# A change to a kernel

A Trainium2 kernel in raw Bass. Each change is traced through the code before it is run; then its result is given, and at the end why.

## The inputs

From the reference program:

~~~python
D_MODEL = 2048
BATCH = 1
SEQ = 256
DEPTH = 1
DEC_BATCH = 8
DEC_SEQ = 4
PAST_LEN = 2048
PAGE_SIZE = 128
MIX_A = D_MODEL // 2
MIX_B = D_MODEL - MIX_A
A_HEAD = 64
A_HEADS = MIX_A // A_HEAD
A_DECAY_RANK = 64
A_ICL_RANK = 64
A_GATE_RANK = 128
A_GN_EPS = A_HEAD * 1e-5
B_HEADS = 4
B_DV = MIX_B // B_HEADS
B_DQK = B_DV // 2
B_CONV = 4
B_CHUNK = 64
PEER_HEADS = 8
PEER_NKEYS = 128
PEER_NEXP = PEER_NKEYS * PEER_NKEYS
PEER_DKEY = 256
PEER_TOPK = 16
PEER_BLOCK = 128
NORM_EPS = 1e-6
A_SHIFT_COLS = 3 * MIX_A + A_DECAY_RANK + A_ICL_RANK + A_GATE_RANK
B_QK_COLS = 2 * B_HEADS * B_DQK
B_REST_COLS = 2 * MIX_B + 2 * B_HEADS
N_IN = A_SHIFT_COLS + B_QK_COLS + B_REST_COLS
A_SPLITS = (MIX_A, 2 * MIX_A, 3 * MIX_A, 3 * MIX_A + A_DECAY_RANK, 3 * MIX_A + A_DECAY_RANK + A_ICL_RANK)
B_SPLITS = (MIX_B, 2 * MIX_B, 2 * MIX_B + B_HEADS)
kernel_name = 'hybrid_rwkv7_mlstm_peer_step'
~~~

The reference program's inputs, by name, type and shape:

~~~text
x_prompt: float32 [1, 256, 2048]
x_sample: float32 [8, 4, 2048]
c_prompt: float32 [1, 2048]
c_sample: float32 [8, 2048]
state_rwkv_shift: float32 [1, 8, 3328]
state_rwkv_wkv: float32 [1, 8, 16, 64, 64]
state_mlstm_conv: float32 [1, 8, 3, 1024]
state_mlstm_C: float32 [1, 8, 4, 128, 256]
state_mlstm_n: float32 [1, 8, 4, 128]
state_mlstm_m: float32 [1, 8, 4]
w_ada: float32 [1, 2048, 12288]
b_ada: float32 [1, 12288]
norm_mix_g: float32 [1, 2048]
w_in: float32 [1, 2048, 6408]
a_mu: float32 [1, 3328]
a_w0: float32 [1, 1024]
a_w2: float32 [1, 64, 1024]
a_a0: float32 [1, 1024]
a_a2: float32 [1, 64, 1024]
a_g2: float32 [1, 128, 1024]
a_kk: float32 [1, 1024]
a_ka: float32 [1, 1024]
a_rk: float32 [1, 16, 64]
a_lnw: float32 [1, 1024]
a_lnb: float32 [1, 1024]
b_conv_w: float32 [1, 4, 1024]
b_conv_b: float32 [1, 1024]
b_ig_bias: float32 [1, 4]
b_fg_bias: float32 [1, 4]
b_norm_g: float32 [1, 1024]
w_out: float32 [1, 2048, 2048]
norm_ffn_g: float32 [1, 2048]
peer_wq: float32 [1, 2048, 2048]
peer_keys: float32 [1, 2, 8, 128, 128]
peer_u: float32 [1, 16384, 2048]
peer_v: float32 [1, 16384, 2048]
w_ada_final: float32 [2048, 4096]
b_ada_final: float32 [4096]
norm_final_g: float32 [2048]
~~~

## The kernel

This version passes the check below. Parts that the changes do not touch are left out, as marked.

~~~python
import math
from contextlib import ExitStack
import numpy as np
import concourse.bass as bass
from concourse import mybir
F32 = mybir.dt.float32
F32R = mybir.dt.float32r
U32 = mybir.dt.uint32
ALU = mybir.AluOpType
ACT = mybir.ActivationFunctionType
AX = mybir.AxisListType
P = 128
D = 2048
KT = D // P
TP, NB, TS = 256, 8, 4
SM = NB * TS
N = TP + SM
NS = NB + 1
MIX = D // 2
MT = MIX // P
AH, AHD = 16, 64
SHIFT = 3 * MIX + 256
AT = SHIFT // P
BH, DQK, DV = 4, 128, 256
CONV = 4
L = 64
CH = TP // L
PAIRS = CH // 2
HG = 8
PH, NK, TOPK = 8, 128, 16
NEG = -3.0e38
def columns(sizes):
    at, out = 0, {}
# ... lines 34 to 38 left out
LEVELS = 6
# ... lines 40 to 42 left out
PRM, PRM_N = columns([
# ... lines 44 to 49 left out
M_MODS = M_CST0 + CST0_N
# ... lines 51 to 55 left out
AUX, AUX_N = columns([("n0", NB * BH), ("m0", NB), ("conv", MT * NB * 3), ("shift", AT * NB), ("wg", KT * 36),
                      ("w2", MIX), ("a2", MIX), ("g2", MIX)])
M_AUX = M_SILC + KT * 32
M_ADAS = M_AUX + (AUX_N + 7) // 8 * 8
M_YMIX = M_ADAS + D
M_H = M_YMIX + KT * N
M_Q = M_H + KT * N
QUARTER = NK // 4
# ... lines 64 to 66 left out
M_ACTS = M_H2HI + KT * N
M_VACT = M_ACTS + 2 * QUARTER * N
M_PICKT = M_VACT + 8 * N
M_X1 = 45200
# ... lines 71 to 76 left out
M_TMP = M_HOT + 3 * HOT_TOKENS * 2 * NK
# ... lines 78 to 84 left out
        at, n = cols[name]
# ... lines 86 to 115 left out
    at, n = CST1["sel"]
# ... lines 117 to 133 left out
    def link(self, ins):
        self.n = self.n + 1
        ins.then_inc(self.sem, 1)
        self.eng.wait_ge(self.sem, self.n)
def build(nc, T):
    ctx = ExitStack()
    with ctx:
        kept = ctx.enter_context(nc.sbuf_tensor("kept", [P, M_BASE], F32))
        staged = ctx.enter_context(nc.sbuf_tensor("staged", [P, ARENA - M_BASE], F32))
        ps = [ctx.enter_context(nc.psum_tensor(f"bank{i}", [P, 512], F32)) for i in range(8)]
        sems = {}
        def S(name):
            if name not in sems:
                sems[name] = ctx.enter_context(nc.semaphore(name))
            return sems[name]
# ... lines 149 to 157 left out
        def cst1(name, *dims, rows=P):
            return words(M_CST1 + CST1[name][0], *(dims or (CST1[name][1],)), rows=rows)
        def prm(name, i=None, n=1, rows=P, first=0):
            at, size = PRM[name]
            return words(M_PRM + at + (i or 0), n if i is not None else size, rows=rows, first=first)
        def aux(name, *dims, rows=P):
            return words(M_AUX + AUX[name][0], *(dims or (AUX[name][1],)), rows=rows)
        def over(v, axis, n):
            v = v.unsqueeze(axis)
            return v.broadcast_to([n if i == axis else d for i, d in enumerate(v.shape)])
        ident, ones, iota = cst0("ident"), cst0("ones"), cst0("iota")
        blk = cst1("blk")
        mods = words(M_MODS, 8, KT, NS)
        SH_A, SC_A, G_A, SH_C, SC_C, G_C, SH_F, SC_F = range(8)
# ... lines 172 to 175 left out
        ymix = words(M_YMIX, KT, N)
# ... lines 177 to 221 left out
        hh = words(M_AUX + AUX["wg"][0], 2, N)
# ... lines 223 to 232 left out
        low = words(za + 2 * MT * N, 2, N)
        ar = words(M_Q, MT, 2, N)
        b0 = M_Q + 2 * MT * N
        B = words(b0, MT, N)
# ... lines 237 to 246 left out
        HW = AH * AHD
        G = words(m1, AH, 5, L)
        m2 = m1 + 5 * AH * L
# ... lines 250 to 266 left out
        HS = AH * SM // 4
        wkv_s = words(M_H, MT, NB, AHD)
        armz = words(m1, 2, MT, NB, SM)
        s0 = m1 + 2 * MT * NB * SM
        Btok_s, ktok_s2, vtok_s2 = (words(s0 + e * 256, 4, AHD) for e in range(3))
        W_s = words(s0 + 768, 2, 2, AHD)
        assert s0 + 1024 <= m2
        vm, SAm = words(m2, 4, NB, AHD), words(m2 + 2 * HW, 4, NB, AHD)
        G_s = words(M_AUX + AUX["a2"][0], 2, 2, 2, 2 * SM)
        Ti_s, Tt_s, X_s, mk_s = (words(M_AUX + AUX["a2"][0] + 4 * HS + e * HS, 4, SM) for e in range(4))
        SA_s = words(M_AUX + AUX["w2"][0], 4, AHD)
        Yt = words(M_AUX + AUX["w2"][0] + 256, 2, 2, AHD)
        h2 = words(M_H2, KT, N)
        x1 = words(M_X1, KT, N)
# ... lines 281 to 286 left out
        x1sq = words(m4, KT, N)
        rms2 = words(m4 + KT * N, 2, N)
# ... lines 289 to 292 left out
        m_hi_out = (b0 + MT * N + 7) // 8 * 8
        assert m4 + 3 * N <= m_hi_out and m_hi_out + D <= gain2_at
        m_yhi = (m4 + KT * N + 2 * N + KT * NS + SM + 7) // 8 * 8
# ... lines 296 to 317 left out
        xo = x1
        ysq = words(M_ACTS, KT, N)
        yn = words(M_ACTS + KT * N, KT, N)
        rms3 = words(M_ACTS + 2 * KT * N, 2, N)
        gain3 = words(M_ACTS + 2 * KT * N + 2 * N, KT, NS)
        xs3 = words(M_TMP, SM)
        base = nc.lookup_mloc(kept).addr
        assert nc.lookup_mloc(staged).addr == base + 4 * M_BASE
        def parts(name, at, *dims):
            t = nc.alloc_sbuf_tensor_at(name, [P, math.prod(dims)], F32R, offset=base + 4 * at)[:, :]
            if len(dims) > 1:
                names = "abcd"[:len(dims)]
                t = t.rearrange(f"p ({' '.join(names)}) -> p {' '.join(names)}", **dict(zip(names[1:], dims[1:])))
            return t
        ring_lo = parts("ring_lo", M_RING, RING_SLOTS, D)
        hi_front = [parts("hi_front0", q5, D), parts("hi_front1", M_ADAS, D)]
        hi_peer = parts("hi_peer", M_HI2, 2, D)
        h_hi, h_lo = parts("h_hi", q5 + D, KT, N), parts("h_lo", M_H, KT, N)
        assert q5 + D + KT * N <= za
        early = [words(q5 + D + KT * N + b * D, D) for b in range(2)]
        assert (q5 + D + KT * N) % 8 == 0 and q5 + D + KT * N + 2 * D <= za + MT * N
# ... lines 339 to 346 stand in the diff
            names = " ".join("xyz"[:len(v.shape) - 2])
            return v[..., TP:N].rearrange(f"p {names} (b t) -> p {names} b t", t=TS)
        ADA_TILES, Z_TILES = KT, 2 * AT - 2
# ... lines 350 to 352 left out
        n_wo = n_ada1 + 4 * ADA_TILES
        n_q = n_wo + KT
        n_p = n_q + KT
        SEG = QUARTER
# ... lines 357 to 364 left out
        def acts_split_n(n):
            s = (n - n_p) // SEG
            return SEG * sum(what == "v" for what, _ in segments[:s]) + (n - n_p) % SEG
        def hi_slot(n):
            return hi_front[n % 2] if n < n_ada1 else hi_out[n % 2] if n < n_q else hi_peer[:, n % 2]
        def half_order(n):
            return (1, 0) if n_wo <= n < n_q else (0, 1)
# ... lines 372 to 378 stand in the diff
        HI_ORDER = [0, 1, 2, 4] + [kt for b in range(3, KT - 3, 2) for kt in (b, b + 3)] + [13, 15]
        def xn_made(kt):
            return XN_ORDER.index(kt) + 1
        def h2_high(kt):
            at = HI_ORDER.index(kt)
            return HI_BASE["h2"] + at + 1 + (at >= 2)
# ... lines 385 to 392 stand in the diff
            return slice(64 + 32 * (f // 4), 64 + 32 * (f // 4) + n)
        PART = [slice(64 * e, 64 * e + 64) for e in range(2)]
        QUAD = [slice(32 * e, 32 * e + 32) for e in range(4)]
# ... lines 396 to 405 left out
        GRAMS, MASKS, X_SUMS = 8 * PAIRS, LEVELS * PAIRS, 2 * LEVELS * PAIRS
# ... lines 407 to 423 left out
        def _(sp):
# ... lines 425 to 500 left out
            for s, (what, q) in enumerate(segments):
# ... lines 502 to 514 left out
                else:
                    for half in range(2):
                        with sp.Fori(0, SEG // 16) as i:
                            for j in range(8):
                                n = n0 + half * SEG // 2 + j
                                src = v_dram[bass.ds(i * 16 + (q * QUARTER + 2 * j), 2), :,
                                             half * D // 2:(half + 1) * D // 2]
                                sp.wait_ge(used, i * 8 + (n - RING_SLOTS + 1))
                                sp.dma_start(ring[n % RING_SLOTS].rearrange("p (b d) -> p b d", b=2),
                                             src.rearrange("b a d -> a b d")).then_inc(landed[n % RING_SLOTS], 16)
                                if s == 6 and j % 4 == 3:
# ... lines 526 to 533 stand in the diff
        def _(pool):
            for name, count in (("z_free", 2), ("zq_free", 2), ("zx_free", 2), ("out_free", 2), ("q_free", 2),
                                ("hot_done", 3), ("gelu_done", 4), ("gates_copied", 3), ("gates_stored0", 16),
                                ("gates_stored1", 16), ("g_mul", 3), ("x1_squared", 1), ("gates_applied", 2)):
                pool.sem_inc(S(name), count)
# ... lines 539 to 573 left out
            for p in range(PAIRS):
# ... lines 575 to 579 left out
                for i in range(LEVELS):
# ... lines 581 to 584 left out
                    pool.tensor_tensor(mk[i % 2], G[:, :, 0, :], over(level_mask[:, i], 1, AH),
                                       ALU.mult).then_inc(S("masked_ready"), 1)
# ... lines 587 to 590 left out
                if p == 0:
                    pool.wait_ge(S("rk_made"), 2)
                    pool.tensor_tensor(k, k, over(prm("rk"), 2, N), ALU.mult).then_inc(S("rk_ready"), 1)
            pool.wait_ge(S("y_sum"), CH - 2)
# ... lines 595 to 604 stand in the diff
                lo(n_wo + j)
            def pool_low(kt):
                pool.wait_ge(S("act_hi"), h2_high(kt))
                pool.tensor_tensor(h2_lo[:, kt, 0:TP], h2[:, kt, 0:TP], h2_hi[:, kt, 0:TP].bitcast(F32),
                                   ALU.subtract).then_inc(S("pool_split"), 1)
            for j in range(2, RING_SLOTS):
                lo(n_wo + j)
            pool.wait_ge(S("wkv_new"), MT)
            pool.dma_start(T["wkv_s"], wkv_s).then_inc(S("wkv_stored"), 16)
# ... lines 614 to 616 left out
            for kt in H2_POOL:
                h2_kt = h2[:, kt, 0:TP]
                pool.wait_ge(S("xn_ready"), xn_made(kt))
                pool.tensor_scalar(h2_kt, h2_kt, mods[:, SH_C, kt, 0:1], None, ALU.add).then_inc(S("pool_shift"), 1)
# ... lines 621 to 623 left out
            for j in range(1, RING_SLOTS):
                lo(n_q + j)
# ... lines 626 to 631 stand in the diff
                                   ).then_inc(S("y_done_pool"), 1)
        @block.tensor
        def _(pe):
            def matmul(out, lhsT, rhs, start=True, stop=True):
                return pe.matmul(out, lhsT, rhs, start=start, stop=stop)
# ... lines 637 to 689 left out
            def dense(n, hi, lo, i, bank, split=None, middle=None):
                w_hi, w_lo = hi_slot(n), ring_lo[:, n % RING_SLOTS]
                rows = [*range(MT, KT), *range(MT)] if split == "y" else [*range(KT)]
                for kt in range(KT):
                    ka = rows[kt]
                    if kt == 8 and middle is not None:
                        early_step(i, middle)
                    if kt % 8 == 0:
                        pe.wait_ge(S("lo_ready"), i * 8 + (2 * dense_index(n) + kt // 8 + 1))
                    if split == "h2":
                        if kt % 4 == 0:
                            pe.wait_ge(S("act_split"), SPLIT_BASE["h2"] + 1 + sum(t < kt + 4 for t in H2_DVE))
                            pe.wait_ge(S("pool_split"), sum(t < kt + 4 for t in H2_POOL))
                    elif split == "y":
                        if kt % 8 == 0:
                            pe.wait_ge(S("act_split"), SPLIT_BASE["y"] + (1 if kt == 0 else 1 + MT))
                    elif split and kt % SPLITS[split][0] == 0:
                        pe.wait_ge(S("act_split"), SPLIT_BASE[split] + SPLITS[split][1] * (kt // SPLITS[split][0] + 1))
                    cols = slice(ka * P, (ka + 1) * P)
                    kh = y_at(ka) if split == "y" else ka
                    for e, (w, a, at) in enumerate(((w_hi, hi, kh), (w_hi, lo, ka), (w_lo, hi, kh))):
                        mm = matmul(ps[bank][:, 0:N], w[:, cols], a[:, at, :], kt == 0 and e == 0,
                                    kt == KT - 1 and e == 2)
                mm.then_inc(used, 1)
# ... lines 714 to 1038 left out
            for hh in range(4):
                fi, hp = hh // 2, hh % 2
# ... lines 1041 to 1043 left out
            for hh in range(4):
                fi, hp = hh // 2, hh % 2
# ... lines 1046 to 1054 left out
            for b in range(NB):
                for fi in range(2):
                    for g in range(4):
                        for hp in range(2):
                            f = 2 * g + fi
                            mm = matmul(ps[4 + hp][QUAD[g], fi * AHD:(fi + 1) * AHD], armz[PART[hp], 0, f, b, :],
                                        wkv_s[PART[hp], f, b, :], False, fi == 1 and b == NB - 1)
# ... lines 1062 to 1075 stand in the diff
                        for hp in range(2):
                            f = 2 * g + fi
                            mm = matmul(ps[2 + hp][QUAD[g], fi * AHD:(fi + 1) * AHD], armz[PART[hp], 1, f, b, :],
# ... lines 1079 to 1085 stand in the diff
                    mm = matmul(ps[2 + hp][QUAD[g], fi * AHD:(fi + 1) * AHD], G_s[QUAD[g], 0, fi, hp, SM:2 * SM],
                                SA_s[QUAD[g], hh, :], False, fi == 1)
            mm.then_inc(S("yt_sum"), 1)
# ... lines 1089 to 1105 stand in the diff
            assert not pending
            ada_turn(7)
            pe.wait_ge(S("y_taken"), CH + 1)
            for f in range(MT):
# ... lines 1110 to 1113 left out
                matmul(ps[(2, 3, 6, 7)[f % 4]][:, 0:N], blk, ymix[:, f, :]).then_inc(S("mean_sum"), 1)
            pe.wait_ge(S("centred"), 5)
            for f in range(MT):
                pe.wait_ge(S("ysq_ready"), f + 1)
                one = 6 - 2 * (f % 4)
                mm = matmul(ps[2][head_rows(f, 32), 0:N], cst1("comp")[:, one:one + 32], ysq_mix[:, f, :], f % 4 == 0, f % 4 == 3)
            mm.then_inc(S("head_sum"), 1)
# ... lines 1121 to 1153 stand in the diff
                    pe.wait_ge(S("q_free"), i * 4 + (j + 1))
                    dense(n_q + j, h2_hi, h2_lo, i, j % 2, "h2")
# ... lines 1156 to 1235 left out
            for s, (what, q) in enumerate(segments):
                if what == "u":
                    u_segment(s, q)
                else:
# ... lines 1240 to 1251 stand in the diff
            eps = prm("eps", 0)
            def activate(out, in_, func, **kw):
                return act.activation(out, in_, func, **kw)
            def copy(out, in_):
                return act.activation(out, in_, ACT.Copy)
            def root(out, in_, scale, bias):
                return act.activation(out, in_, ACT.Sqrt, bias=bias, scale=scale)
            def norm_root(roots, c, bank):
                act.wait_ge(S("square_sum"), c)
                root(roots[:, 0, :], ps[bank][:, 0:N], 1.0 / D, eps).then_inc(S("norm_root"), 1)
# ... lines 1262 to 1303 left out
            for kt in range(KT):
                ins = activate(xsq[:, kt, :], xT[:, kt, :], ACT.Square)
# ... lines 1306 to 1423 left out
            for f in range(MT):
                ins = activate(kd[:, f, :], B[:, f, :], ACT.Identity, bias=omk[:, f:f + 1], scale=prm("ka", f))
# ... lines 1426 to 1483 left out
            act.wait_ge(S("tok_ready"), GRAMS + 1)
            copy(ktok_s2.rearrange("p h x -> p (h x)"), ps[1][:, 0:256]).then_inc(S("tok_done"), 1)
            act.wait_ge(S("x_sum"), X_SUMS + 2)
            copy(X_s.rearrange("p h t -> p (h t)"), ps[0][:, 0:4 * SM]).then_inc(S("x_copied"), 1)
            ada_more(4)
# ... lines 1489 to 1497 stand in the diff
            ins.then_inc(S("bonus_ready"), 1)
# ... lines 1499 to 1505 stand in the diff
            for fi in range(2):
                ins = copy(ymix[:, fi:MT:2, TP:N], ps[2][:, fi * P:(fi + 1) * P].rearrange("p (g t) -> p g t", g=4))
            ins.then_inc(S("y_taken"), 1)
            ada_store(7)
            for f in range(MT):
                act.wait_ge(S("centred"), f + 1)
                activate(ysq_mix[:, f, :], ymix[:, f, :], ACT.Square).then_inc(S("ysq_ready"), 1)
# ... lines 1513 to 1523 stand in the diff
                act.wait_ge(S("out_free"), i * 4 + (m + 3))
                activate(x1sq[:, 1 + j % 2, :], x1[:, bass.ds(i * 4 + m, 1)].rearrange("p o n -> p (o n)"), ACT.Square
                         ).then_inc(S("x1_squared"), 1)
            with act.Fori(0, KT // 4 - 1) as i:
                for j in range(4):
                    square_out(i, j, j)
# ... lines 1530 to 1536 stand in the diff
                    copy(h2_hi[:, :, TP:N], h2[:, :, TP:N]).then_inc(S("act_hi"), 1)
                if kt in H2_POOL:
                    act.wait_ge(S("pool_shift"), H2_POOL.index(kt) + 1)
                    copy(h2_hi[:, kt, 0:TP], h2[:, kt, 0:TP]).then_inc(S("act_hi"), 1)
                else:
                    act.wait_ge(S("xn_ready"), xn_made(kt))
                    activate(h2_hi[:, kt, 0:TP], h2[:, kt, 0:TP], ACT.Identity, bias=mods[:, SH_C, kt, 0:1]
                             ).then_inc(S("act_hi"), 1)
# ... lines 1545 to 1549 left out
            for b in range(3):
                w = P if b < 2 else SM
                act.wait_ge(S("scores"), b + 1)
                for q in range(4):
                    ins = copy(sc[0:w, b, 4 * q:4 * q + 4].rearrange("p g k -> p (g k)"), ps[4 * (b % 2) + q][0:w, :])
                ins.then_inc(S("score_copied"), 1)
            for s, (what, q) in enumerate(segments):
                n0 = n_p + s * SEG
                def tile(i, j, ahead=True):
                    act.wait_ge(used, i * 4 + (n0 + j + 1))
                    if ahead:
                        hi(n0 + j + 2, i)
                    if what == "u":
                        activate(acts[q % 2][:, bass.ds(i * 4 + j, 1), :].rearrange("p o n -> p (o n)"), ps[j % 4][:, 0:N],
                                 ACT.Gelu).then_inc(S("gelu_done"), 1)
# ... lines 1565 to 1596 left out
                elif s == 7:
# ... lines 1598 to 1602 left out
                        for kt in (2 * j, 2 * j + 1):
                            y_square(kt)
# ... lines 1605 to 1612 stand in the diff
                            tile(i, j)
            root(words(M_TMP, 1), eps, 1.0 / D, eps)
# ... lines 1615 to 1621 stand in the diff
        @block.vector
        def _(dve):
# ... lines 1624 to 1626 left out
            stt = dve.scalar_tensor_tensor
# ... lines 1628 to 1666 left out
            CW = TP + 56
            dve.wait_ge(S("inputs_ready"), 11)
            for is_k in range(2):
                scale = 1.0 if is_k == 0 else DQK ** -0.5
                for j in range(4):
# ... lines 1672 to 1678 left out
                    for tap in range(1, CONV):
                        ins = stt(out=conv[:, 0, 0:CW], in0=z[:, tap:tap + CW], scalar=wcol[tap], in1=conv[:, 0, 0:CW],
# ... lines 1681 to 1697 left out
            link(dve.tensor_copy(row["g2"], row["g"]))
# ... lines 1699 to 1737 left out
            for u, (what, b, g) in enumerate(fills):
                dve.wait_ge(S("turn_ready"), u + 1)
                src = ps[(4, 5, 0, 1)[u % 4]][:, :]
                if what == "v":
                    out = vtok[:, b] if b < 2 else vtok_s
                    ins = dve.tensor_copy(out[:, 2 * g:2 * g + 2, 0:DV], src.rearrange("p (h d) -> p h d", h=2))
# ... lines 1744 to 1779 left out
            for h in range(BH):
# ... lines 1781 to 1809 left out
                for i in range(2):
                    n = 2 * h + i
                    ins = stt(out=hh[:, i, :], in0=hh[:, i, :], scalar=prm("bnorm", n), in1=rec[:, 1, :], op0=ALU.mult,
# ... lines 1813 to 1823 left out
            for f in range(MT):
                dve.wait_ge(S("low_used"), 2 * f + 1)
                ins = dve.tensor_tensor_scan(lg[:, f, :], cst1("wreset"), sig[:, f, :], 0.0, ALU.mult, ALU.add)
# ... lines 1827 to 1858 left out
            for p in range(PAIRS):
# ... lines 1860 to 1885 left out
                    if p == 0 and i < 3:
                        operand(i, slice(P, N))
# ... lines 1888 to 1893 stand in the diff
                    for j in range(2):
                        if p == 0 and j == 0:
                            continue
# ... lines 1897 to 1902 left out
                for j in range(2):
                    c = 2 * p + j
                    dve.wait_ge(S("step_ready"), c + 1)
# ... lines 1906 to 1913 stand in the diff
                   over(over(cst1("sboth"), 1, 2), 1, 2), ALU.mult).then_inc(S("gram_done"), 1)
            for e, dst in enumerate((Btok_s, vtok_s2)):
                dve.tensor_copy(dst.rearrange("p h x -> p (h x)"), ps[e][:, 256:512]).then_inc(S("tok_done"), 1)
            def mask_s(i):
                tt(mk_s, G_s[:, 0, :, :, 0:SM].rearrange("p f e t -> p (f e) t"), over(cst1("slevel", 2, SM)[:, i], 1, 4),
                   ALU.mult).then_inc(S("masked_ready"), 1)
# ... lines 1920 to 1922 left out
            dve.wait_ge(S("gram_done"), GRAMS + 2)
            mask_s(0)
            dve.wait_ge(S("masked_ready"), MASKS + 1)
            link(add_s(Tt_s, mk_s))
            dve.wait_ge(S("x_sum"), X_SUMS + 1)
# ... lines 1928 to 1938 stand in the diff
                return ps[STATE_BANKS[fi][g]][:, :].rearrange("p (b i) -> p b i", b=NB)
            def decay_over(fi, g):
                return over(cen_s[:, 2 * g + fi, :], 2, AHD)
            dve.wait_ge(S("wkv_sum"), 1)
            for g in range(4):
                s_f = wkv_s[:, 2 * g]
                tt(s_f, s_f, state_bank(0, g), ALU.add).then_inc(S("wkv_added"), 1)
            for f in range(MT):
# ... lines 1947 to 1973 stand in the diff
                tt(state_bank(1, g), wkv_s[:, 2 * g + 1], state_bank(1, g), ALU.add).then_inc(S("wkv_added"), 1)
            for g in range(4):
                dve.wait_ge(S("wkv_added"), 4 + g + 1)
                tt(wkv_s[:, 2 * g + 1], state_bank(1, g), decay_over(1, g), ALU.mult).then_inc(S("wkv_new"), 1)
            def gated_add(src, dst, gate, gate_s):
                own = src[:, TP:N].rearrange("p (b t) -> p b t", t=TS)
                link(tt(own, own, over(gate_s, 2, TS), ALU.mult))
                stt(out=dst[:, 0:TP], in0=src[:, 0:TP], scalar=gate, in1=dst[:, 0:TP], op0=ALU.mult, op1=ALU.add)
                return tt(dst[:, TP:N], src[:, TP:N], dst[:, TP:N], ALU.add)
# ... lines 1983 to 1990 left out
            for first, last in ((0, X_FRONT // 4), (X_FRONT // 4, KT // 4)):
                if first:
                    dve.wait_ge(S("x_back"), 16)
                with dve.Fori(first, last) as i:
                    chain.n = i * 4 + base
                    for j in range(4):
                        dve.wait_ge(S("x1_squared"), i * 4 + (j + 1))
                        dve.wait_ge(S("squares"), i * 4 + (j + 1))
                        tt(sums, sums, x1sq[:, 1 + (j + 1) % 2], ALU.add).then_inc(S("squares"), 1)
                        dve.wait_ge(used, i * 4 + (n_wo + j + 1))
                        dve.wait_ge(S("out_free"), i * 4 + (j + 2))
# ... lines 2002 to 2008 stand in the diff
            link(tt(h2s, samp(x1), over(gain2[:, :, 1:], 3, TS), ALU.mult))
            dve.wait_ge(S("norm_root"), 2)
            link(dve.reciprocal(ps[3][:, 0:N], rms2[:, 0, :]))
            def h2_low(kt):
                dve.wait_ge(S("act_hi"), h2_high(kt))
                stt(out=h2_lo[:, kt, 0:TP], in0=h2[:, kt, 0:TP], scalar=mods[:, SH_C, kt, 0:1],
                    in1=h2_hi[:, kt, 0:TP].bitcast(F32), op0=ALU.add, op1=ALU.subtract).then_inc(S("act_split"), 1)
# ... lines 2016 to 2033 left out
            for b in range(3):
                w = P if b < 2 else SM
                R = slice(0, w)
# ... lines 2037 to 2039 left out
                def best16(src, rest, out, index, groups):
                    for g in range(groups):
                        ins = dve.max(out[R, g, 0:8], src[R, g])
                    link(ins)
                    for g in range(groups):
                        dve.max_index(index[R, g, 0:8], out[R, g, 0:8], src[R, g])
                        ins = dve.match_replace(rest[R, g], out[R, g, 0:8], src[R, g], NEG)
                    link(ins)
                    for g in range(groups):
                        ins = dve.max(out[R, g, 8:16], rest[R, g])
                    link(ins)
                    for g in range(groups):
                        ins = dve.max_index(index[R, g, 8:16], out[R, g, 8:16], rest[R, g])
# ... lines 2053 to 2075 left out
            for b in range(3):
                R = slice(0, P if b < 2 else SM)
                link(dve.tensor_reduce(psum8[R, b, 0], best[R, b], AX.X, ALU.add))
                link(dve.reciprocal(psum8[R, b, 1], psum8[R, b, 0]))
                ins = tt(pick[R, b, 2].rearrange("p (h s) -> p h s", h=PH), best[R, b], over(psum8[R, b, 1], 2, TOPK), ALU.mult)
            ins.then_inc(S("picks_ready"), 1)
            for b in range(3):
                w = P if b < 2 else SM
                dve.wait_ge(S("picks_turned"), b + 1)
                ins = dve.tensor_copy(pickT[:, :, b * P:b * P + w],
# ... lines 2086 to 2092 left out
                    def at(row):
                        return pickT[:, row, bass.ds(token + t, 1)]
# ... lines 2095 to 2118 left out
            def v_acts(s, q):
# ... lines 2120 to 2122 left out
                for half in range(2):
                    n1 = n0 + half * SEG // 2
                    if s == 6:
                        for j in range(1, 16):
                            split_acts(n1 + j, q, 2 * j)
                            if half == 0 and j == 1:
                                dve.wait_ge(S("gelu_done"), 4 * SEG + 4)
                            if j % 4 == 3:
                                apply_gates(3, 2 * half + j // 8, j // 4 % 2)
                    elif s == 7 and half == 1:
                        for j in range(1, 16):
                            split_acts(n1 + j, q, 2 * j)
                            if j == 9:
                                dve.wait_ge(S("squares"), 1 + KT + 8)
                            if j >= 9:
# ... lines 2138 to 2144 stand in the diff
                                split_acts(n1 + j, q, 2 * j, i)
                        for j in range(13, 16):
                            split_acts(n1 + j, q, 2 * j)
                    if half == 0:
                        split_acts(n1 + SEG // 2, q, 0)
# ... lines 2150 to 2163 left out
            for s, (what, q) in enumerate(segments):
# ... lines 2165 to 2177 left out
                elif what == "u" and q:
                    dve.wait_ge(S("gelu_done"), q * SEG + 4)
# ... lines 2180 to 2182 left out
                elif what == "v":
                    if q:
                        dve.wait_ge(S("gates_applied"), 8 * q + 2)
# ... lines 2186 to 2200 stand in the diff
}
def tiled(w):
    c = w.shape[1] // P
    return np.ascontiguousarray(w.reshape(KT, P, c, P).transpose(2, 1, 0, 3)).reshape(c, P, D)
# ... lines 2205 to 2207 left out
def kernel(x_prompt, x_sample, c_prompt, c_sample, state_rwkv_shift, state_rwkv_wkv, state_mlstm_conv,
# ... lines 2209 to 2217 left out
    prm = np.zeros((P, PRM_N), f)
    def vec(name, a):
        at, n = PRM[name]
# ... lines 2221 to 2226 left out
    at = PRM["gatebias"][0]
# ... lines 2228 to 2242 left out
    ins = {
# ... lines 2244 to 2271 left out
    wkv_s = o["wkv_s"].reshape(2, AHD, MT, NB, AHD).transpose(3, 2, 0, 4, 1).reshape(1, NB, AH, AHD, AHD)
# ... lines 2273 to 2277 left out
~~~

## The check

Each version is built for the chip and then run in the instruction-level simulator with its race detector on. The run must end, and the outputs must be finite and agree with the reference within bounds. A version can fail by a data race, a semaphore race, a deadlock, NaN or inf, wrong values, a read of memory that it has not written, or a refusal by the build. The simulator fills memory that was never written with NaN and refuses most reads of bytes that still belong to an earlier tile.

## Change 1, to the kernel above

~~~diff
--- before.py
+++ after.py
@@ -339,8 +339,8 @@
         wg_at = za + MT * N
         wg_hi, wg_lo = parts("wg_hi", wg_at, KT, 36), parts("wg_lo", wg_at + KT * 36, KT, 36)
         y_hi, y_lo = parts("y_hi", m_yhi, KT, N), parts("y_lo", M_YMIX, KT, N)
-        hi_out = [parts("hi_out0", m_hi_out, D), parts("hi_out1", m2, D)]
-        assert m2 + D <= M_X1 and m_yhi + KT * N <= m2
+        hi_out = [parts("hi_out0", m_hi_out, D), parts("hi_out1", 30520 - D, D)]
+        assert m_yhi + KT * N <= m2 and M_ACTS + KT * N <= 30520 - D
         h2_hi, h2_lo = parts("h2_hi", M_H2HI, KT, N), parts("h2_lo", M_H2, KT, N)
         act_hi, act_lo = parts("act_hi", M_VACT, 2, 2, N), parts("act_lo", M_VACT + 4 * N, 2, 2, N)
         def samp(v):
@@ -372,7 +372,9 @@
         SPLITS = {"h": (4, 5), "y": (8, 1)}
         HI_BASE = {"h": 1, "y": 21, "h2": 30}
         SPLIT_BASE = {"h": 1, "y": 21, "h2": 30}
-        YN_POOL = [kt for kt in range(KT) if kt % 2 == 1]
+        YN_POOL = [3, 6, 9, 12, 14]
+        YN_ACT = [kt for kt in range(KT) if kt not in YN_POOL]
+        LATE_SUMS = range(8, KT - 2)
         H2_POOL = list(range(3, KT, 2))
         H2_DVE = [kt for kt in range(KT) if kt not in H2_POOL]
         XN_ORDER = [0, 1, 3, 2] + [kt for b in range(5, KT, 2) for kt in (b, b - 1)]
@@ -385,8 +387,9 @@
         HEAD_ORDER = (0, 4, 1, 5, 2, 6, 3, 7)
         def head_bank(f):
             return 2 * (f // 4) + f % 2
-        SPREAD_BANKS = (0, 1, 6, 0, 1, 6, 1, 6)
-        STATE_BANKS = ((0, 1, 4, 5), (2, 3, 4, 5))
+        SPREAD_BANKS, GATE_BANKS, OUT_BANKS = (2, 3), (0, 1), (2, 3)
+        STATE_BANKS = ((0, 1, 4, 5), (4, 5, 6, 7))
+        x1_sum = ps[4]
         def y_at(kt):
             return (kt + MT) % KT
         def head_rows(f, n=8):
@@ -526,8 +529,8 @@
                                     load_gates(3, half * 2 + i, j // 4)
             sp.wait_ge(S("y_done"), 1)
             for b in range(4):
-                sp.wait_ge(S("y_done_act"), 2 * b + 2)
-                sp.wait_ge(S("y_done_pool"), 2 * b + 2)
+                sp.wait_ge(S("y_done_act"), sum(kt < 4 * b + 4 for kt in YN_ACT))
+                sp.wait_ge(S("y_done_pool"), sum(kt < 4 * b + 4 for kt in YN_POOL))
                 sp.dma_start(T["y"][:, 4 * b:4 * b + 4], yn[:, 4 * b:4 * b + 4]).then_inc(S("y_stored"), 16)
             sp.wait_ge(S("y_stored"), 64)
         @block.gpsimd
@@ -595,10 +598,11 @@
             pool.dma_start(wkv_s, T["wkv0"]).then_inc(S("wkv_landed"), 16)
             pool.tensor_tensor(armz[:, 0], over(ar[:, :, 0, TP:N], 2, NB), over(cst1("seqcol", NB, SM), 1, MT),
                                ALU.mult).then_inc(S("armz_a"), 1)
+            pool.wait_ge(S("masked_ready"), MASKS + 2)
+            pool.wait_ge(S("tok_done"), GRAMS + 2)
+            pool.tensor_tensor(vm, over(vtok_s2, 2, NB), over(over(cst1("seq"), 1, 4), 3, AHD), ALU.mult).then_inc(S("vm_ready"), 1)
             pool.wait_ge(S("rk_taken"), MT)
             pool.tensor_tensor(kf, kf, vf, ALU.mult).then_inc(S("bonus_ready"), 1)
-            pool.wait_ge(S("tok_done"), GRAMS + 2)
-            pool.tensor_tensor(vm, over(vtok_s2, 2, NB), over(over(cst1("seq"), 1, 4), 3, AHD), ALU.mult).then_inc(S("vm_ready"), 1)
             pool.wait_ge(S("state_step"), CH)
             pool.dma_start(T["wkv_p"], state).then_inc(S("wkv_stored"), 16)
             for j in range(2):
@@ -626,6 +630,16 @@
             lo_tiles(n_q + RING_SLOTS, n_end - n_q - RING_SLOTS)
             for slot in range(2):
                 pool.wait_ge(S(f"c_stored{slot}"), 32)
+            pool.wait_ge(S("final_step"), 1)
+            for at, kt in enumerate(LATE_SUMS):
+                pool.wait_ge(S("squares"), 1 + KT + kt + 1)
+                if at:
+                    pool.wait_ge(S("late_sum"), at)
+                pool.tensor_tensor(ysq[:, 0], ysq[:, 0], ysq[:, kt], ALU.add).then_inc(S("late_sum"), 1)
+            pool.wait_ge(S("final_step"), 4)
+            pool.tensor_tensor(yn[:, :, TP:N], yn[:, :, TP:N], over(xs3, 1, KT), ALU.mult).then_inc(S("final_step"), 1)
+            pool.wait_ge(S("final_step"), 5)
+            pool.tensor_tensor(samp(yn), samp(yn), over(mods[:, SH_F, :, 1:], 3, TS), ALU.add).then_inc(S("y_done"), 1)
             for kt in YN_POOL:
                 pool.wait_ge(S("xn_ready"), KT + kt + 1)
                 pool.tensor_scalar(yn[:, kt, 0:TP], yn[:, kt, 0:TP], mods[:, SH_F, kt, 0:1], None, ALU.add
@@ -1062,14 +1076,14 @@
             mm.then_inc(S("w_sum"), 1)
             pe.wait_ge(S("x_copied"), X_COPIES + 1)
             times_s(0, X_s, Tt_s).then_inc(S("t_sum"), 1)
-            pe.wait_ge(S("w_copied"), 1)
+            pe.wait_ge(S("sample_copied"), 1)
             pe.wait_ge(S("t_added"), T_ADDS * PAIRS + 1)
             pe.wait_ge(S("tok_done"), GRAMS + 3)
             for hh in range(4):
                 for g in range(4):
                     mm = matmul(ps[1][QUAD[g], hh * AHD:(hh + 1) * AHD], Tt_s[QUAD[g], hh, :], W_s[QUAD[g], hh // 2, hh % 2, :])
             mm.then_inc(S("sa_sum"), 1)
-            pe.wait_ge(S("armz_r"), 1)
+            pe.wait_ge(S("sample_products"), 1)
             for b in range(NB):
                 for fi in range(2):
                     for g in range(4):
@@ -1079,7 +1093,7 @@
                                         wkv_s[PART[hp], f, b, :], False, False)
             mm.then_inc(S("w_sum"), 1)
             pe.wait_ge(S("w_sum"), 2)
-            pe.wait_ge(S("sa_copied"), 1)
+            pe.wait_ge(S("sample_copied"), 2)
             for hh in range(4):
                 fi, hp = hh // 2, hh % 2
                 for g in range(4):
@@ -1089,17 +1103,21 @@
             ada_more(4)
             pe.wait_ge(S("tok_done"), GRAMS + 3)
             pe.wait_ge(S("vm_ready"), 1)
-            pe.wait_ge(S("sam_ready"), 1)
-            def new_states(fi):
-                for e, (lhsT, rhs) in enumerate(((Btok_s, SAm), (ktok_s2, vm))):
-                    for hp in range(2):
-                        for g in range(4):
-                            hh = 2 * fi + hp
-                            mm = matmul(ps[STATE_BANKS[fi][g]][PART[hp], :], lhsT[QUAD[g], hh, :],
-                                        rhs[QUAD[g], hh].rearrange("p b i -> p (b i)"), e == 0, e == 1)
-                mm.then_inc(S("wkv_sum"), 1)
-            new_states(0)
-            pe.wait_ge(S("yt_copied"), 1)
+            pe.wait_ge(S("sample_products"), 2)
+            def new_states(fi, e, only=None):
+                lhsT, rhs = ((Btok_s, SAm), (ktok_s2, vm))[e]
+                for hp in range(2):
+                    for g in range(4):
+                        if only is not None and 4 * hp + g not in (2 * only, 2 * only + 1):
+                            continue
+                        hh = 2 * fi + hp
+                        mm = matmul(ps[STATE_BANKS[fi][g]][PART[hp], :], lhsT[QUAD[g], hh, :],
+                                    rhs[QUAD[g], hh].rearrange("p b i -> p (b i)"), e == 0, e == 1)
+                if e and only in (None, 3):
+                    mm.then_inc(S("wkv_sum"), 1)
+            for e in range(2):
+                new_states(0, e)
+            pe.wait_ge(S("sample_copied"), 3)
             for fi in range(2):
                 mm = turn(ps[2][:, fi * P:(fi + 1) * P], Yt[:, fi].rearrange("p e i -> p (e i)"))
             mm.then_inc(S("y_sum"), 1)
@@ -1121,33 +1139,35 @@
             pe.wait_ge(S("centred"), MT)
             def gate(i):
                 f = HEAD_ORDER[i]
-                if i:
-                    pe.wait_ge(S("gated"), i)
-                matmul(ps[7][:, 0:N], aux("g2")[:, f * P:(f + 1) * P], low[:, 1, :]).then_inc(S("gate_sum"), 1)
+                if i >= 2:
+                    pe.wait_ge(S("act_split"), SPLIT_BASE["y"] + 1 + i - 1)
+                matmul(ps[GATE_BANKS[i % 2]][:, 0:N], aux("g2")[:, f * P:(f + 1) * P], low[:, 1, :]).then_inc(S("gate_sum"), 1)
             def spread(i):
                 f = HEAD_ORDER[i]
-                if i >= 3:
-                    behind = max(m for m in range(i) if SPREAD_BANKS[m] == SPREAD_BANKS[i])
-                    pe.wait_ge(S("act_split"), SPLIT_BASE["y"] + 1 + behind + 1)
-                matmul(ps[SPREAD_BANKS[i]][:, 0:N], cst1("sel")[head_rows(f), (f % 4) * P:(f % 4 + 1) * P],
+                if i >= 2:
+                    pe.wait_ge(S("spread_used"), i - 1)
+                matmul(ps[SPREAD_BANKS[i % 2]][:, 0:N], cst1("sel")[head_rows(f), (f % 4) * P:(f % 4 + 1) * P],
                        words(M_AUX, N, rows=8, first=head_rows(f).start)).then_inc(S("head_spread"), 1)
-            gate(0)
             pe.wait_ge(S("wkv_added"), 4)
-            pe.wait_ge(S("head_root"), 2)
-            new_states(1)
+            for i in range(2):
+                gate(i)
+            new_states(1, 0)
             pe.wait_ge(S("head_inverse"), 2)
-            spread(0)
-            for i in range(1, MT):
+            for i in range(MT):
                 spread(i)
-                gate(i)
+                if i >= 2:
+                    gate(i)
+                if 1 <= i <= 4:
+                    new_states(1, 1, i - 1)
+            pe.wait_ge(S("spread_used"), MT - 1)
             with pe.Fori(0, KT // 4) as i:
                 for j in range(4):
                     pe.wait_ge(S("out_free"), i * 4 + (j + 1))
-                    dense(n_wo + j, y_hi, y_lo, i, j % 2, "y")
+                    dense(n_wo + j, y_hi, y_lo, i, OUT_BANKS[j % 2], "y")
             pe.wait_ge(S("squares"), 1 + KT)
-            matmul(ps[2][:, 0:N], ones, x1sq[:, 0, :], True, False)
+            matmul(x1_sum[:, 0:N], ones, x1sq[:, 0, :], True, False)
             pe.wait_ge(S("x1_squared"), KT + 1)
-            matmul(ps[2][:, 0:N], ones, x1sq[:, 1 + (KT - 1) % 2, :], False, True).then_inc(S("square_sum"), 1)
+            matmul(x1_sum[:, 0:N], ones, x1sq[:, 1 + (KT - 1) % 2, :], False, True).then_inc(S("square_sum"), 1)
             pe.wait_ge(S("out_free"), KT + 2)
             with pe.Fori(0, KT // 4) as i:
                 for j in range(4):
@@ -1240,12 +1260,12 @@
                     pe.wait_ge(S("gates_copied"), 12 * GATE_BODIES + 3)
                     v_segment(s, q)
             pe.wait_ge(S("out_taken"), 57)
-            pe.wait_ge(S("y_half_sum"), 1)
-            matmul(ps[0][:, 0:N], ones, ysq[:, 0, :], True, False)
-            for kt in range(8, KT):
-                pe.wait_ge(S("squares"), 1 + KT + kt + 1)
-                mm = matmul(ps[0][:, 0:N], ones, ysq[:, kt, :], False, kt == KT - 1)
-            mm.then_inc(S("square_sum"), 1)
+            pe.wait_ge(S("squares"), 1 + KT + KT - 1)
+            matmul(ps[0][:, 0:N], ones, ysq[:, KT - 2, :], True, False)
+            pe.wait_ge(S("late_sum"), len(LATE_SUMS))
+            matmul(ps[0][:, 0:N], ones, ysq[:, 0, :], False, False)
+            pe.wait_ge(S("squares"), 1 + KT + KT)
+            matmul(ps[0][:, 0:N], ones, ysq[:, KT - 1, :], False, True).then_inc(S("square_sum"), 1)
         @block.scalar
         def _(act):
             chain = Chain(act, S("act_step"))
@@ -1489,9 +1509,9 @@
             act.wait_ge(S("w_sum"), 1)
             for hp in range(2):
                 ins = copy(W_s[:, :, hp, :], ps[4 + hp][:, 0:P].rearrange("p (f i) -> p f i", f=2))
-            ins.then_inc(S("w_copied"), 1)
+            ins.then_inc(S("sample_copied"), 1)
             act.wait_ge(S("sa_sum"), 1)
-            copy(SA_s.rearrange("p h i -> p (h i)"), ps[1][:, 0:256]).then_inc(S("sa_copied"), 1)
+            copy(SA_s.rearrange("p h i -> p (h i)"), ps[1][:, 0:256]).then_inc(S("sample_copied"), 1)
             act.wait_ge(S("bonus_ready"), 1)
             for f in range(MT):
                 ins = activate(k[:, f, :], k[:, f, :], ACT.Identity, bias=prm("lnb", f))
@@ -1499,7 +1519,7 @@
             act.wait_ge(S("yt_sum"), 1)
             for hp in range(2):
                 ins = copy(Yt[:, :, hp, :], ps[2 + hp][:, 0:P].rearrange("p (f i) -> p f i", f=2))
-            ins.then_inc(S("yt_copied"), 1)
+            ins.then_inc(S("sample_copied"), 1)
             copy(y_hi[:, 0:MT], ymix[:, MT:KT]).then_inc(S("act_hi"), 1)
             ada_more(4)
             act.wait_ge(S("y_sum"), CH)
@@ -1513,11 +1533,13 @@
             act.wait_ge(S("head_sum"), 2)
             root(headed, ps[2][64:128, 0:N], 1.0 / AHD, prm("gneps", 0, rows=64, first=64)).then_inc(S("head_root"), 1)
             hi(n_wo)
-            act.wait_ge(S("wkv_sum"), 2)
+            act.wait_ge(S("wkv_stored"), 16)
             hi(n_wo + 1)
             for i, f in enumerate(HEAD_ORDER):
                 act.wait_ge(S("gated"), i + 1)
-                copy(y_hi[:, y_at(f)], ps[SPREAD_BANKS[i]][:, 0:N]).then_inc(S("act_hi"), 1)
+                if i == 5:
+                    act.wait_ge(S("wkv_sum"), 2)
+                copy(y_hi[:, y_at(f)], ps[GATE_BANKS[i % 2]][:, 0:N]).then_inc(S("act_hi"), 1)
             def square_out(i, j, m):
                 act.wait_ge(used, i * 4 + (n_wo + m + 1))
                 hi(n_wo + m + 2, i)
@@ -1530,7 +1552,7 @@
             with act.Fori(0, 1) as i:
                 for j in range(4):
                     square_out(i, j, KT - 4 + j)
-            norm_root(rms2, 2, 2)
+            norm_root(rms2, 2, 4)
             for at, kt in enumerate(HI_ORDER):
                 if at == 2:
                     act.wait_ge(S("inputs_ready"), 12)
@@ -1605,8 +1627,8 @@
                     with act.Fori(0, 2) as i:
                         for j in range(4):
                             tile(i, 20 + j)
-                    for j in range(4):
-                        tile(SEG // 4 - 1, j, j < 2)
+                    for j in range(2):
+                        tile(SEG // 4 - 1, j)
                 else:
                     with act.Fori(0, SEG // 4) as i:
                         for j in range(4):
@@ -1615,7 +1637,7 @@
             for kt in range(8, KT):
                 y_square(kt)
             norm_root(rms3, 3, 0)
-            for kt in range(0, KT, 2):
+            for kt in YN_ACT:
                 act.wait_ge(S("xn_ready"), KT + kt + 1)
                 activate(yn[:, kt, 0:TP], yn[:, kt, 0:TP], ACT.Identity, bias=mods[:, SH_F, kt, 0:1]
                          ).then_inc(S("y_done_act"), 1)
@@ -1888,6 +1910,9 @@
                 for g in range(2, 4):
                     dve.wait_ge(S("pu_ready"), 4 * p + g + 1)
                     dve.tensor_copy(PU[:, 4 * g:4 * g + 4].rearrange("p h e x -> p (h e x)"), ps[g][:, :]).then_inc(S("pu_dve"), 1)
+                if p == PAIRS - 1:
+                    dve.tensor_copy(Ti_s, over(cst1("seye"), 1, 4))
+                    dve.tensor_copy(Tt_s, over(cst1("seye"), 1, 4))
                 n = 4 * p - 2 if p else 0
                 for fh in range(2):
                     fs = slice(4 * fh, 4 * fh + 4)
@@ -1906,8 +1931,6 @@
                     out = Sc[(c + 1) % 2] if c < CH - 1 else state
                     tt(out, ps[2 + j][:, :].rearrange("p (f i) -> p f i", f=MT), over(cen[:, 1, :, c], 2, AHD),
                        ALU.mult).then_inc(S("state_step"), 1)
-            dve.tensor_copy(Ti_s, over(cst1("seye"), 1, 4))
-            dve.tensor_copy(Tt_s, over(cst1("seye"), 1, 4))
             dve.wait_ge(S("gram_ready"), GRAMS + 1)
             for hp in range(2):
                 tt(G_s[:, :, :, hp, :], ps[hp][:, 0:256].rearrange("p (q f x) -> p q f x", q=2, f=2),
@@ -1928,11 +1951,11 @@
             link(add_s(Ti_s, bank0))
             mask_s(1)
             tt(armz[:, 1], over(ar[:, :, 1, TP:N], 2, NB), over(cst1("seqcol", NB, SM), 1, MT),
-               ALU.mult).then_inc(S("armz_r"), 1)
+               ALU.mult).then_inc(S("sample_products"), 1)
             dve.wait_ge(S("t_sum"), T_SUMS + 1)
             add_s(Tt_s, bank0).then_inc(S("t_added"), 1)
-            dve.wait_ge(S("sa_copied"), 1)
-            tt(SAm, over(SA_s, 2, NB), over(over(cst1("seq"), 1, 4), 3, AHD), ALU.mult).then_inc(S("sam_ready"), 1)
+            dve.wait_ge(S("sample_copied"), 2)
+            tt(SAm, over(SA_s, 2, NB), over(over(cst1("seq"), 1, 4), 3, AHD), ALU.mult).then_inc(S("sample_products"), 1)
             dve.wait_ge(S("act_hi"), HI_BASE["y"] + 1)
             tt(y_lo[:, MT:KT], ymix[:, MT:KT], y_hi[:, 0:MT].bitcast(F32), ALU.subtract).then_inc(S("act_split"), 1)
             def state_bank(fi, g):
@@ -1947,27 +1970,28 @@
                 dve.wait_ge(S("mean_sum"), f + 1)
                 stt(out=ymix[:, f, :], in0=ps[(2, 3, 6, 7)[f % 4]][:, 0:N], scalar=-1.0 / AHD, in1=ymix[:, f, :], op0=ALU.mult,
                     op1=ALU.add).then_inc(S("centred"), 1)
+            for g in range(4):
+                s_f = wkv_s[:, 2 * g]
+                dve.wait_ge(S("wkv_added"), g + 1)
+                tt(s_f, s_f, decay_over(0, g), ALU.mult).then_inc(S("wkv_new"), 1)
             dve.wait_ge(S("head_root"), 2)
             dve.reciprocal(headed, headed).then_inc(S("head_inverse"), 1)
-            dve.wait_ge(S("wkv_added"), 4)
-            for g in range(4):
-                s_f = wkv_s[:, 2 * g]
-                tt(s_f, s_f, decay_over(0, g), ALU.mult).then_inc(S("wkv_new"), 1)
             def low_part(i):
                 f = HEAD_ORDER[i]
                 dve.wait_ge(S("act_hi"), HI_BASE["y"] + 1 + i + 1)
-                tt(y_lo[:, f], ps[SPREAD_BANKS[i]][:, 0:N], y_hi[:, y_at(f)].bitcast(F32), ALU.subtract
+                tt(y_lo[:, f], ps[GATE_BANKS[i % 2]][:, 0:N], y_hi[:, y_at(f)].bitcast(F32), ALU.subtract
                    ).then_inc(S("act_split"), 1)
             dve.wait_ge(S("bonus_ready"), 2)
             for i, f in enumerate(HEAD_ORDER):
-                y = ps[SPREAD_BANKS[i]][:, 0:N]
+                y, s_, g_ = ymix[:, f, :], ps[SPREAD_BANKS[i % 2]][:, 0:N], ps[GATE_BANKS[i % 2]][:, 0:N]
                 dve.wait_ge(S("head_spread"), MT + i + 1)
-                link(stt(out=y, in0=ymix[:, f, :], scalar=prm("lnw", f), in1=y, op0=ALU.mult, op1=ALU.mult))
-                link(tt(ymix[:, f, :], y, k[:, f, :], ALU.add))
-                dve.wait_ge(S("gate_sum"), i + 1)
-                tt(y, ps[7][:, 0:N], ymix[:, f, :], ALU.mult).then_inc(S("gated"), 1)
+                link(stt(out=s_, in0=y, scalar=prm("lnw", f), in1=s_, op0=ALU.mult, op1=ALU.mult))
                 if i:
                     low_part(i - 1)
+                tt(y, s_, k[:, f, :], ALU.add).then_inc(S("spread_used"), 1)
+                dve.wait_ge(S("spread_used"), i + 1)
+                dve.wait_ge(S("gate_sum"), i + 1)
+                tt(g_, g_, y, ALU.mult).then_inc(S("gated"), 1)
             low_part(MT - 1)
             dve.wait_ge(S("wkv_sum"), 2)
             for g in range(4):
@@ -2002,7 +2026,7 @@
                         def at(a):
                             return a[:, bass.ds(i * 4 + j, 1)].rearrange("p o n -> p (o n)")
                         ga = at(mods[:, G_A])
-                        gated_add(ps[j % 2], at(x1), ga[:, 0:1], ga[:, 1:NS]).then_inc(S("out_free"), 1)
+                        gated_add(ps[OUT_BANKS[j % 2]], at(x1), ga[:, 0:1], ga[:, 1:NS]).then_inc(S("out_free"), 1)
             chain.n = base + KT
             dve.wait_ge(S("out_free"), KT + 2)
             h2s = samp(h2)
@@ -2138,7 +2162,7 @@
                                 link(tt(ysq[:, 0], ysq[:, 0], ysq[:, j - 8], ALU.add))
                         link(stt(out=gain3, in0=mods[:, SC_F], scalar=1.0, in1=over(prm("gfin"), 2, NS), op0=ALU.add,
                                  op1=ALU.mult))
-                        dve.sem_inc(S("y_half_sum"), 1)
+                        dve.sem_inc(S("final_step"), 1)
                     else:
                         with dve.Fori(0, 3) as i:
                             for j in range(1, 5):
@@ -2186,15 +2210,14 @@
                     v_acts(s, q)
             dve.wait_ge(S("out_taken"), 64)
             yns = samp(yn)
-            link(tt(yns, samp(xo), over(gain3[:, :, 1:], 3, TS), ALU.mult))
+            tt(yns, samp(xo), over(gain3[:, :, 1:], 3, TS), ALU.mult).then_inc(S("final_step"), 1)
             dve.wait_ge(S("norm_root"), 3)
-            link(dve.reciprocal(ps[3][:, 0:N], rms3[:, 0, :]))
+            dve.reciprocal(ps[3][:, 0:N], rms3[:, 0, :]).then_inc(S("final_step"), 1)
+            dve.wait_ge(S("final_step"), 3)
+            dve.tensor_copy(xs3, ps[3][:, TP:N]).then_inc(S("final_step"), 1)
             for kt in range(KT):
                 stt(out=yn[:, kt, 0:TP], in0=xo[:, kt, 0:TP], scalar=gain3[:, kt, 0:1], in1=ps[3][:, 0:TP],
                     op0=ALU.mult, op1=ALU.mult).then_inc(S("xn_ready"), 1)
-                if kt == 3:
-                    link(tt(yn[:, :, TP:N], yn[:, :, TP:N], over(ps[3][:, TP:N], 1, KT), ALU.mult))
-                    tt(yns, yns, over(mods[:, SH_F, :, 1:], 3, TS), ALU.add).then_inc(S("y_done"), 1)
 OUTS = {
     "y": (P, KT, N), "shift_all": (P, AT, NS), "wkv_p": (P, MT, AHD), "wkv_s": (P, MT, NB, AHD),
     "conv_all": (P, MT, NS, 3), "c_p": (BH, P, DV), "c_s": (BH, P, NB, DV), "n_all": (P, BH, NS), "m_all": (BH, NS),
~~~

### Trace

1. Hunks in order.
 - `hi_out[1]` moves from `m2` to words 28472..30520. Its asserts change.
 - `YN_POOL`, `YN_ACT` and `LATE_SUMS` (8..13) are set.
 - Banks: `SPREAD_BANKS` (2,3), `GATE_BANKS` (0,1), `OUT_BANKS` (2,3), `STATE_BANKS[1]` (4,5,6,7), `x1_sum` = `ps[4]`.
 - SP: new `y_done_*` counts.
 - Pool: `vm` is made earlier; late sums and the sample tail of `yn` are added.
 - PE: `sample_copied` and `sample_products` replace four semaphores. `new_states` is split, the gate/spread pipeline is new, the output bank changes, and so does the final square sum.
 - ACT: the same renames, `wkv_stored` before `hi(n_wo + 1)`, `wkv_sum` at i == 5, two `tile` calls removed, `YN_ACT`.
 - DVE: `Ti_s`/`Tt_s` set earlier, `wkv_new` earlier, new head loop, `final_step`.

2. `sample_copied`: can a wait be met by the wrong increment? All three increments are on ACT: W_s, then SA_s, then Yt. The second needs `sa_sum`, which PE gives after waiting for 1. The third needs `yt_sum`, which follows PE's wait for 2. The values are fixed. `sample_products` has two DVE increments, `armz[:, 1]` then `SAm`, and the second waits for `sample_copied` 2. PE waits for 1 before the armz matmuls and 2 before `new_states`. Closed.

3. Pool `vm`. The added wait is `masked_ready >= MASKS + 2`, met by DVE's `mask_s(1)`. In the printed lines DVE reaches it through `x_sum` and its own adds, and nothing there needs `bonus_ready` or `vm_ready`. ACT waits for `bonus_ready` 1 only after SA_s, so no cycle shows. DVE's `vtok_s2` copy precedes `mask_s(1)` in its strict FIFO, so `vm` reads written data. `rk_taken` no longer precedes `vm`, but it still precedes `kf*vf`, whose operand it guards. The earlier users of `m2` stand in omitted lines.

4. `Ti_s` and `Tt_s` are set in pair 1. They lie in the `a2` words (offsets 512..768), above G_s (512 words). The old users are the `a2` matmuls of an earlier phase, which this DVE queue comes after, and the masks `mk[1]`, whose last PE reads in pair 1 precede the `pu_ready` that DVE has waited for. The first readers come later, after `gram_done` and the waits on DVE's own `masked_ready`. No failure shows.

5. `new_states`. Stage 0 uses banks 0, 1, 4, 5 in the old order. For fi = 1, PE waits for `centred` MT (frees 6, 7) and `wkv_added` 4 (frees 0, 1, 4, 5). Gates 0 and 1 go to banks 0 and 1, and e = 0 starts the groups in 4..7. The e = 1 parts are only = 0: hp0 g0,g1; 1: hp0 g2,g3; 2: hp1 g0,g1; 3: hp1 g2,g3. That is all eight products once, and only = 3 increments `wkv_sum`. Does an interleaved start clear their bits? Gate and spread write banks 0..3 only, and the zero region is a bank times quadrants (the Trainium skill, PSUM page). hp0 and hp1 share a bank but not a quadrant. The row tiles g go to different banks. Closed.

6. Head loop.
 - i = 0: spread in bank 2, gate in bank 0. Bank 2 held the head sum; `head_inverse` 2 follows ACT's root of it.
 - i = 1: bank 3 was freed by `centred` MT.
 - i = 2: spread waits for `spread_used` 1, DVE's last read of spread 0. Gate waits for `act_split` base + 1 + 1, `low_part(0)`, which follows ACT's copy of bank 0.
 - i = 7: `spread_used` 6 is head 5, the last user of bank 3; gate waits for `low_part(5)`.
 - DVE: the `stt` is linked before `tt(y, s_, k)`, and the wait `spread_used >= i + 1` orders y before `tt(g_, g_, y)`. `low_part(i - 1)` overwrites `ymix` f of the previous head (y_lo shares M_YMIX) after its last read. No instruction takes two PSUM tensors.

7. Does ACT's `wkv_sum` 2 at i == 5 close a cycle? PE gives it at the end of i = 4. That needs `spread_used` 3 and `low_part(2)`, so `act_hi` of head 2, before the wait. Closed.
 Which y_hi slots does it protect? HEAD_ORDER gives slots 8, 12, 9, 13, 10, then 14, 11, 15. Slots 14 and 15 lie highest, near `ktok_s2` at m2-768..m2-512. Slot 13 ends at m_yhi + 4032. It misses `ktok_s2` if m2 - (m_yhi + 4608) is at least 192; `m4` and `m1` are in omitted lines. `Btok_s` is read by e = 0, issued before spread 0. Since PE completes matmuls in order (tensor engine page), that read is over by slot 13.

8. `hi_out[1]` and `wkv_stored >= 16`. This semaphore takes two DMAs of 16, wkv_p and wkv_s. Can parts of both fill the count? Pool issues wkv_s only after `wkv_new` MT. Its last four follow `low_part(7)`, which needs ACT's copy 7, after ACT's wait. Only wkv_p is in flight, so 16 means it has landed. wkv_p needs `state_step` CH only, so no cycle. What else lives in 28472..30520 cannot be told, because the base constants are omitted. Leaving `m2` is what keeps `vm` alive for the later stage 1.

9. Output dense in banks 2 and 3. PE waits for `spread_used` 7: head 6 has left bank 2. Bank 3 is first written by the second dense. The first one waits at kt = 8 for SPLIT_BASE + 1 + MT, `low_part(7)`, which follows head 7's add. DVE adds from `OUT_BANKS[j % 2]`, the same bank, under `used`. `x1_sum` in bank 4 starts after `squares` 1 + KT, DVE work that follows `wkv_new` 8. ACT reads bank 4 through `norm_root(rms2, 2, 4)`. DVE then writes ps[3] after its own last add there. Closed.

10. Final sums. Pool waits for `final_step` 1 (after DVE's linked sum of tiles 0..7), then adds kt 8..13, each under `squares` 17 + kt + 1 and its own `late_sum`. PE adds tile 14 (`squares` 32), then tile 0 after `late_sum` 6, then tile 15 (`squares` 33). Every tile is counted once; start is on the first, stop on the last.

11. `final_step`: sem_inc 1, scaled yn 2, reciprocal 3, xs3 4, all DVE; Pool 5. DVE waits for 3 before reading ps[3]; Pool waits for 4, then 5. Pool reads xs3, yn and mods, all SBUF, as Pool's lack of PSUM access demands. ACT's dummy root writes word 0 of `M_TMP`, the same word as xs3; it precedes `norm_root` 3 on ACT, and DVE waits for that. Closed.

12. Stores: YN_ACT has 11 tiles. Counts per block are ACT 3, 6, 9, 11 and Pool 1, 2, 3, 5, and `y_done` covers the samples. The two lists cover 0..15 once.

13. The removed ACT `tile` calls for j = 2, 3 ran with `ahead` False in a "v" segment. In the printed part they were waits on `used` alone. j = 0, 1 still call `hi` for the last two tiles. `y_square`'s own wait is omitted; `used` alone did not show that DVE had taken the last eight outputs.

14. Weighing. No fault follows from the printed lines. The riskiest new access is the earlier fill of `hi_out[1]` at 28472. Its `wkv_stored` wait is sound by step 8, but its neighbours are unseen, as is the slot 13 margin of step 7. The bank and semaphore changes close by count. The forecast is a pass.

Verdict before the run: it passes the check (chance of passing: 77 in 100).

### Result

The version passed the check. It also gave the right result on a Trainium2 chip.

## Why change 1 passed

A near version failed with a data race:

~~~text
PsumBankConflict: PSUM bank conflict (core 0): PE WRITE(bank2) and the earlier DVE READ(bank2) both use PSUM bank 2, partitions 0-31, and nothing orders them: the earlier instruction is DVE instruction #546 and engine PE is only synchronized with DVE instructions through #545.
Prior Instruction I-17747 : DVE TensorTensor out=[dt.float32@staged_set+10256:[[43168, 128], [1, 288]]] in=[dt.float32@bank2_set:[[512, 128], [1, 288]], dt.float32@staged_set+38848:[[43168, 128], [1, 288]]] op=AluOpType.add  update:S[spread_used]++1
[cut]
~~~

From that version to this one:

~~~diff
--- before.py
+++ after.py
@@ -1160,4 +1160,5 @@
                 if 1 <= i <= 4:
                     new_states(1, 1, i - 1)
+            pe.wait_ge(S("spread_used"), MT - 1)
             with pe.Fori(0, KT // 4) as i:
                 for j in range(4):
~~~

The riskiest handover is bank 2. `SPREAD_BANKS` and `OUT_BANKS` are both (2, 3), so the first output `dense` writes the bank that held head 6's spread.

Before it, `spread(7)` waits only for `spread_used` 6, which covers heads 0 to 5. `gate(7)` waits for `act_split` at `SPLIT_BASE["y"] + 7`, which is `low_part(5)`. DVE issues `low_part(5)` in trip i = 6 just before `tt(y, s_, k[:, f, :], ALU.add)`, the last read of bank 2. The line `pe.wait_ge(S("spread_used"), MT - 1)` waits for 7, that very add.

The near version lacks only this line. Its message names a PE write and a DVE add reading bank2 that updates `spread_used`, with PE synchronized through #545 and the add being #546. By the code's order #545 is likely `low_part(5)` and #546 head 6's add; the message names no head.

Bank 3 needs no extra line: the first `dense` waits at kt = 8 for `SPLIT_BASE["y"] + 1 + MT`, `low_part(7)`, which follows head 7's add.

The deciding rule is in the message, and the PSUM page agrees: two engines must not use one bank and quadrant at once. The near version on a chip: not run.

The trace in hindsight. The forecast was right. Step 9 decided it: "`spread_used` 7: head 6 has left bank 2", and it closed bank 3 through `low_part(7)`. Step 6 gave the weaker waits of i = 7 correctly.

Step 8 is false in "wkv_p needs `state_step` CH only": on the same Pool queue that store also stands behind `masked_ready` MASKS + 2, `tok_done` GRAMS + 2 and `rk_taken` MT. Its conclusion of no cycle survives. Step 1 miscounts: `sample_copied` replaces three semaphores (`w_copied`, `sa_copied`, `yt_copied`) and `sample_products` two (`armz_r`, `sam_ready`), so five are replaced, not four. Step 2 counts the increments correctly.

Steps 3, 4, 7, 8 and 13 rested partly on left-out lines. The pass settles, for the simulator, the slot 13 margin and the neighbours of words 28472 to 30520; the correct chip run is consistent with both but proves no ordering.

To carry over. When a later PE phase takes over PSUM banks used in rotation, find the last DVE read of each bank and check that PE's waits cover that read, for example through its own increment or that of a later DVE compute instruction, as for bank 3 here, and not just the DVE instruction issued just before it.
